# A change to a kernel

A Trainium2 kernel in raw Bass for eight cores. Each change is traced through the code before it is run; then its result is given, and at the end why.

## The inputs

From the reference program:

~~~python
D_MODEL = 1024
BATCH = 8
SEQ = 2048
DEPTH = 4
N_META = 16
EXPAND = 2
D_INNER = EXPAND * D_MODEL
POOL_WINDOWS = (2, 4, 8, 16)
N_POOL_GROUPS = len(POOL_WINDOWS)
POOL_GROUP = D_INNER // N_POOL_GROUPS
GLA_HEADS = 4
GLA_DK_TOTAL = D_INNER // 2
GLA_DK = GLA_DK_TOTAL // GLA_HEADS
GLA_DV = D_INNER // GLA_HEADS
GATE_RANK = 16
GATE_TAU = 16.0
CHUNK = 64
EPS = 1e-6
N_POOL_LAYERS = (DEPTH + 1) // 2
N_GLA_LAYERS = DEPTH // 2
GLA_IN = 2 * GLA_DK_TOTAL + 2 * D_INNER + GATE_RANK
kernel_name = "hybrid_pool_gla_meta_trunk"
def setup_inputs(seed: int = 0) -> dict:
    key = jax.random.key(seed)
    ks = jax.random.split(key, 16)
    f32 = jnp.float32
    nrm = lambda k, shape, s: jax.random.normal(k, shape, f32) * s
    return {
        "x": nrm(ks[0], (BATCH, SEQ, D_MODEL), 1.0),
        "meta": nrm(ks[1], (N_META, D_MODEL), 1.0),
        "final_norm": 1.0 + nrm(ks[2], (D_MODEL,), 0.02),
        "pool_norm": 1.0 + nrm(ks[3], (N_POOL_LAYERS, D_MODEL), 0.02),
        "pool_w_in": nrm(ks[4], (N_POOL_LAYERS, D_MODEL, 2 * D_INNER), D_MODEL ** -0.5),
        "pool_w_grp": nrm(ks[5], (N_POOL_LAYERS, N_POOL_GROUPS, POOL_GROUP, POOL_GROUP), POOL_GROUP ** -0.5),
        "pool_scale": 1.0 + nrm(ks[6], (N_POOL_LAYERS, D_INNER), 0.02),
        "pool_w_out": nrm(ks[7], (N_POOL_LAYERS, D_INNER, D_MODEL), D_INNER ** -0.5),
        "gla_norm": 1.0 + nrm(ks[8], (N_GLA_LAYERS, D_MODEL), 0.02),
        "gla_w_in": nrm(ks[9], (N_GLA_LAYERS, D_MODEL, GLA_IN), D_MODEL ** -0.5),
        "gla_w_gate2": nrm(ks[10], (N_GLA_LAYERS, GATE_RANK, GLA_DK_TOTAL), GATE_RANK ** -0.5),
        "gla_b_gate": nrm(ks[11], (N_GLA_LAYERS, GLA_DK_TOTAL), 0.1),
        "gla_head_norm": 1.0 + nrm(ks[12], (N_GLA_LAYERS, D_INNER), 0.02),
        "gla_w_out": nrm(ks[13], (N_GLA_LAYERS, D_INNER, D_MODEL), D_INNER ** -0.5),
    }
~~~

## The kernel

This version passes the check below. Parts that the changes do not touch are left out, as marked.

~~~python
from contextlib import ExitStack
import numpy as np
import concourse.bass as bass
import concourse.mybir as mybir
from concourse.bass_utils import run_bass_kernel_spmd
F32 = mybir.dt.float32
BF16 = mybir.dt.bfloat16
AF = mybir.ActivationFunctionType
ALU = mybir.AluOpType
D = 1024
SEQ = 2048
NMETA = 16
L = SEQ + NMETA
# ... lines 14 to 17 left out
GROUPS = ((0, 3, 2, 1), (1, 3, 2, 0))
OPEN = 3
BLOCKS = [(0, 144)] + [(144 + 256 * k, 256) for k in range(7)] + [(1936, 128)]
NB = len(BLOCKS)
CHUNKS = [[(0, 16), (16, 128)]] + [[(0, 128), (128, 128)]] * 7 + [[(0, 128)]]
FIRST = [0] + [2 * b for b in range(1, NB)]
T = [(li, g, b) for li in range(4) for g in range(4) for b in range(NB)]
NT = len(T)
# ... lines 26 to 29 left out
    def up(self, key, by=1):
        self.n += by
        assert key not in self.val and (self.seen is None or self.seen[key] == self.n)
        self.val[key] = self.n
        return self.sem, by
    def at(self, key):
        return self.sem, (1 if self.seen is None else self.seen[key])
def is_pool(t):
    return 0 <= t < NT and T[t][0] % 2 == 0
# ... lines 39 to 48 left out
OUT_AT = {}
for _t in range(NT):
    OUT_AT.setdefault(_t + lag(_t), []).append(_t)
def norm_of(t, d):
    for u in (t - d, t - d - 1):
        if 0 <= u < NT and T[u][1] == 3 and lag(u) == t - d - u + 1:
            return T[u][0] + 1, T[u][2]
    return None
# ... lines 57 to 65 stand in the diff
def folds(t, half):
    if not 0 <= t < NT:
        return None
    li, g, b = T[t]
    ui = 4 * li + g + 1
# ... lines 71 to 76 left out
    li, g, b = T[t]
    ui = 4 * li + g + 1
# ... lines 79 to 89 left out
def host_consts():
    c = np.zeros((128, 512), np.float32)
    c[:, 0:128] = c[:, 128:256] = np.triu(np.ones((128, 128), np.float32))
    inv = np.ones((4, 16), np.float32)
    for g, w in enumerate(WINS):
        for t in range(16):
            inv[g, t] = float(w) / min(t + 1, w)
    c[:, 256:320] = inv.reshape(1, 64)
    c[:, 320:336] = (np.arange(128)[:, None] % 32 <= np.arange(16)[None, :])
    return c
def program(nc, seen):
# ... lines 101 to 106 stand in the diff
    wg2p = dt("wg2p", [2, 128, 1024])
    cst = dt("cst", [128, 512])
    out = nc.dram_tensor("out", [128, 8 * SEQ], F32, kind="ExternalOutput").ap()
    es = ExitStack()
# ... lines 111 to 117 stand in the diff
    tri4 = sb("tri4", [128, 16], BF16)
    seg = sb("seg", [128, 512], BF16)
    ones = sb("ones", [128, 128], BF16)
    invw = sb("invw", [128, 64], F32)
    vec = sb("vec", [128, 80], F32)
    nbias = sb("nbias", [128, 16], F32)
    gT = sb("gT", [128, 40], F32)
    epsc = sb("epsc", [128, 1], F32)
# ... lines 126 to 134 stand in the diff
    base = nc.sbuf_base - ARENA
    over = lambda name, lo, dtype, shape: nc.alloc_sbuf_tensor_at(name, shape, dtype, offset=base + lo)
# ... lines 137 to 159 left out
    PS = [E(nc.psum_tensor("ps%d" % i, [128, 512], F32)) for i in range(8)]
    SIG = {}
    def signal(name):
        SIG[name] = Signal(E(nc.semaphore(name)), None if seen is None else seen[name])
        return SIG[name]
    consts_set, consts_in, seg_set, wglr_in = [signal(k) for k in ("consts_set", "consts_in", "seg_set", "wglr_in")]
    x_in = [signal("x_in%d" % b) for b in range(NB)]
    stored = [signal("stored%d" % b) for b in range(NB)]
# ... lines 168 to 170 left out
    z_full, u_full, out_full, fold_full, stat_full, rank_full = [signal(k) for k in ("z_full", "u_full", "out_full", "fold_full", "stat_full", "rank_full")]
    gate_full, k_full, q_full, v_full, att_full, core_full, kv_full, row_full = [
        signal(k) for k in ("gate_full", "k_full", "q_full", "v_full", "att_full", "core_full", "kv_full", "row_full")]
    sig_step, u_out, fold_out, sq_done, sqh_done, rstd_step, rank_out = [
        signal(k) for k in ("sig_step", "u_out", "fold_out", "sq_done", "sqh_done", "rstd_step", "rank_out")]
    gate_exp, gate_ln, ek_done, eq_done, v_out, sb_done, o2_done, rs_step = [
        signal(k) for k in ("gate_exp", "gate_ln", "ek_done", "eq_done", "v_out", "sb_done", "o2_done", "rs_step")]
    y_gated, f_step, added, hn_done, sz_gated, am_done, k_done, q_done, s_done, yt_done, scan_done = [
        signal(k) for k in ("y_gated", "f_step", "added", "hn_done", "sz_gated", "am_done", "k_done", "q_done", "s_done", "yt_done", "scan_done")]
    halo, chain, sums, sql_done, os_step, y_scaled, el_done = [
        signal(k) for k in ("halo", "chain", "sums", "sql_done", "os_step", "y_scaled", "el_done")]
# ... lines 182 to 194 stand in the diff
    def lo_of(t):
        return NMETA if T[t][0] == 3 and T[t][2] == 0 else 0
# ... lines 197 to 220 left out
    def out_bank(now, gg):
        if is_pool(now):
            return 4 + (4 * now + gg) % 3
        if now >= NT:
            return (6, 2, 4, 3)[gg]
        if T[now][2] == NB - 1:
            return (4, 6, 7, 2)[gg]
        return ((6, 2, 7, 4) if summed(now) or scaled(now) or T[now][1] == 3 else (6, 7, 4, 2))[gg]
    def k_bank(t):
# ... lines 230 to 237 stand in the diff
            for s, key in left[b]:
                h.wait_ge(*s.at(key))
            left[b] = list(drained)
            return PS[b]
        def z(t, halves=(0, 1)):
            li, g, b = T[t]
            ui, s = 4 * li + g, g % 2
            c0, n = BLOCKS[b]
            pool = li % 2 == 0
            if by_token(t):
# ... lines 248 to 254 stand in the diff
                    ins.then_inc(*z_full.up((t, c)))
                return
            for k in halves:
                if b == 0:
# ... lines 259 to 265 stand in the diff
                    for kc in range(8):
                        w = (Wt[s][1][:, :].rearrange("p (k kc n) -> p k kc n", k=2, kc=8)[:, k, kc, f * 128:(f + 1) * 128] if pool else
                             Wt[s][2][:, :].rearrange("p (kc n) -> p kc n", kc=8)[:, kc, (2 * k + f) * 128:(2 * k + f + 1) * 128])
                        ins = h.matmul(pz[:, f, :], lhsT=w, rhs=hnT[:, kc, c0:c0 + n], start=kc == 0, stop=kc == 7)
                ins.then_inc(*z_full.up((t, k)))
        def u(t):
            li, g, b = T[t]
            ui, s = 4 * li + g, g % 2
            c0, n = BLOCKS[b]
            Wc = Wt[s][0][:, :].rearrange("p (kc n) -> p kc n", kc=8)
            for k in range(2):
# ... lines 277 to 283 stand in the diff
                    for kc in range(8):
                        ins = h.matmul(pu[:, f, :], lhsT=Wc[:, kc, (2 * k + f) * 128:(2 * k + f + 1) * 128], rhs=hnT[:, kc, c0:c0 + n],
                                       start=kc == 0, stop=kc == 7)
                ins.then_inc(*u_full.up((t, k)))
        def outp(t, now):
            li, g, b = T[t]
            ui, s = 4 * li + g, g % 2
            n, lo = BLOCKS[b][1], lo_of(t)
            w = n - lo
            Wo = Wt[s][2 if li % 2 == 0 else 3][:, :].rearrange("p (oc n) -> p oc n", oc=4)
            if b == 0:
                for q in range(4):
                    h.wait_ge(*(w_in[s][2][q].at((ui, "o")) if li % 2 == 0 else wo_scaled.at((ui, q))))
            if by_token(t):
                for landed in outputs_in(t):
# ... lines 299 to 307 stand in the diff
                        ins = h.matmul(po[:, f, :], lhsT=Wo[:, kc, (2 * gg + f) * 128:(2 * gg + f + 1) * 128], rhs=Y[t % 3][:, kc, lo:n],
                                       start=kc == 0, stop=kc == 3)
                ins.then_inc(*out_full.up((t, gg)))
        def fold(ui, mt, p):
# ... lines 312 to 314 left out
            if mt == 0:
                for q in ((2, 3) if ui == 0 else (0, 1)):
                    h.wait_ge(*w_in[1 if ui == 0 else s][2][q].at((ui, "g")))
            if mt % 4 == 0:
                for q in range(2):
                    h.wait_ge(*w_in[s][3][mt // 2 + q].at((ui, "u")))
            bank(p, (fold_out, (ui, mt)))
            for fc in range(4):
# ... lines 323 to 339 stand in the diff
                    ins = h.matmul(PS[p][32 * q:32 * q + 32, 0:n], lhsT=Wglr[:, 2 * q + e_, :], rhs=hnT[:, 2 * q + e_, c0:c0 + n], start=e_ == 0, stop=e_ == 1)
            ins.then_inc(*rank_full.up(lb))
        def gates(t):
            li, g, b = T[t]
            c0, n = BLOCKS[b]
# ... lines 345 to 350 left out
            for dc in range(2):
                ins = h.matmul(pg[:, dc, :], lhsT=wg2[:, (g % 2) * 256 + dc * 128:(g % 2) * 256 + (dc + 1) * 128], rhs=glrT[:, c0:c0 + n], start=True, stop=True)
            ins.then_inc(*gate_full.up(t))
        def qk(t, which):
            li, g, b = T[t]
            ui, s = 4 * li + g, g % 2
            c0, n = BLOCKS[b]
            i = GW[which]
            Wm = Wt[s][0][:, 2048 * i:2048 * i + 2048].rearrange("p (kc n) -> p kc n", kc=8)
            if b == 0:
# ... lines 361 to 367 stand in the diff
            for dc in range(2):
                for kc in range(8):
                    ins = h.matmul(pq[:, dc, :], lhsT=Wm[:, kc, dc * 128:(dc + 1) * 128], rhs=hnT[:, kc, c0:c0 + n], start=kc == 0, stop=kc == 7)
            ins.then_inc(*(k_full if which == "k" else q_full).up(t))
        def v(t, c):
            li, g, b = T[t]
            ui, s = 4 * li + g, g % 2
            c0 = BLOCKS[b][0] + CHUNKS[b][c][0]
# ... lines 376 to 409 left out
        def core(t, c):
# ... lines 411 to 427 left out
            for ec in range(4):
                ins = h.matmul(po[:, ec, :], lhsT=vb[gc % 3][:, ec * 128:(ec + 1) * 128], rhs=am[par][:, o:o + m], start=True, stop=first)
                if not first:
                    for dc in range(2):
                        ins = h.matmul(po[:, ec, :], lhsT=Sb[(gc + 1) % 2][dc][:, ec * 128:(ec + 1) * 128], rhs=qe[par][:, dc, o:o + m], start=False, stop=dc == 1)
            ins.then_inc(*core_full.up((t, c)))
        def rows(t):
            n, lo = BLOCKS[T[t][2]][1], lo_of(t)
            h.wait_ge(*os_step.at((t, len(CHUNKS[T[t][2]]) - 1, 1)))
            bank(5, (rs_step, (t, 0)))
            h.matmul(PS[5][:, lo:n], lhsT=ones[:], rhs=os_[:, lo:n], start=True, stop=True).then_inc(*row_full.up(t))
        h.wait_ge(*consts_set.at("ones"))
        for _ in range(72):
            h.matmul(PS[0][:, 0:128], lhsT=ones[:], rhs=ones[:], start=True, stop=True)
# ... lines 442 to 458 stand in the diff
            if is_pool(t):
                if rb:
                    rank(rb, 3)
# ... lines 462 to 469 stand in the diff
                    outp(t0, t)
# ... lines 471 to 516 left out
    def scalar(h):
# ... lines 518 to 541 left out
        def u_evict(t, k):
# ... lines 543 to 552 left out
            for f in range(2):
                h.activation(out=U[t % 2][:, 2 * k + f, 16:16 + n], in_=pu[:, f, :], func=AF.Copy,
                             scale=pscale(li // 2, GROUPS[li // 2][g] * 4 + 2 * k + f)).then_inc(*u_out.up((t, 2 * k + f)))
        def fold_evict(ui, mt, p):
            h.wait_ge(*fold_full.at((ui, mt)))
# ... lines 558 to 582 stand in the diff
            h.activation(out=r, in_=r, func=AF.Exp, scale=-0.5).then_inc(*rstd_step.up(lb + (1,)))
        def rank_evict(lb, p):
            c0, n = BLOCKS[lb[1]]
            h.wait_ge(*rank_full.at(lb))
            h.activation(out=glrT[:, c0:c0 + n], in_=PS[p][:, 0:n], func=AF.Copy).then_inc(*rank_out.up(lb))
# ... lines 588 to 637 left out
        def row_a(t):
            n, lo = BLOCKS[T[t][2]][1], lo_of(t)
            h.wait_ge(*row_full.at(t))
            h.activation(out=rs[:, lo:n], in_=PS[5][:, lo:n], func=AF.Ln, scale=1.0 / 512, bias=epsc[:, 0:1]).then_inc(*rs_step.up((t, 0)))
        def row_b(t):
            n, lo = BLOCKS[T[t][2]][1], lo_of(t)
            h.wait_ge(*rs_step.at((t, 0)))
            h.activation(out=rs[:, lo:n], in_=rs[:, lo:n], func=AF.Exp, scale=-0.5).then_inc(*rs_step.up((t, 1)))
        squares((0, 0))
# ... lines 647 to 684 stand in the diff
                gates1(t + 1)
            if is_pool(t):
# ... lines 687 to 689 left out
                    rank_evict(rb, 3)
# ... lines 691 to 698 stand in the diff
                if is_gla(t + 1):
# ... lines 700 to 740 left out
    def vector(h):
        def gate_y(t, k):
# ... lines 743 to 749 stand in the diff
            n, w = BLOCKS[b][1], win(t)
# ... lines 751 to 753 left out
            if w == 2:
                h.wait_ge(*y_gated.at((t, 1)))
                h.scalar_tensor_tensor(out=y, in0=F[:, :, 16:16 + n], scalar=0.5, in1=y, op0=ALU.mult, op1=ALU.mult).then_inc(*f_step.up((t, "y")))
                return
            if b == 0:
# ... lines 759 to 762 left out
                h.tensor_tensor(out=F[:, :, 16:32], in0=F[:, :, 16:32], in1=iw, op=ALU.mult).then_inc(*f_step.up((t, "first")))
                h.wait_ge(*f_step.at((t, "first")))
            h.scalar_tensor_tensor(out=F[:, :, 16:16 + n], in0=F[:, :, 16:16 + n], scalar=1.0 / w, in1=U[t % 2][:, :, 16:16 + n],
                                   op0=ALU.mult, op1=ALU.subtract).then_inc(*f_step.up((t, "f")))
# ... lines 767 to 790 stand in the diff
            h.wait_ge(*gate_ln.at(t))
            if t == 9 * 4:
                h.wait_ge(*seg_set.at(0))
            if is_gla(t - 1):
                h.wait_ge(*el_done.at((t - 1, len(CHUNKS[T[t - 1][2]]) - 1)))
                h.wait_ge(*q_done.at(t - 1))
            if n == 256:
                h.tensor_tensor_scan(out=Eq[:, :, :].rearrange("p a b -> p (a b)"), data0=seg[:, :], data1=la[:, :, :].rearrange("p a b -> p (a b)"),
                                     initial=0.0, op0=ALU.mult, op1=ALU.add).then_inc(*scan_done.up(t))
# ... lines 800 to 804 left out
        def gate_sz(t, k):
# ... lines 806 to 809 left out
            if by_token(t):
# ... lines 811 to 814 left out
                h.tensor_tensor(out=zt[k][:, :], in0=PS[k][:, :], in1=s, op=ALU.mult).then_inc(*sz_gated.up((t, k)))
# ... lines 816 to 822 stand in the diff
            n = BLOCKS[b][1]
# ... lines 824 to 874 left out
        def gate_out(t, c):
# ... lines 876 to 878 left out
            if by_token(t):
                h.wait_ge(*rt_step.at((t, c, 1)))
                h.wait_ge(*sz_gated.at((t, c)))
                h.scalar_tensor_tensor(out=yT[c][:, :], in0=PS[5][:, :], scalar=rt[:, c:c + 1], in1=zt[c][:, :],
                                       op0=ALU.mult, op1=ALU.mult).then_inc(*yt_done.up((t, c)))
# ... lines 884 to 889 left out
                    h.wait_ge(*landed)
# ... lines 891 to 925 stand in the diff
            if early and not (is_pool(t) and lb):
                mean(t - 1)
            if is_pool(t):
                if lb:
                    normalize(lb, range(8))
# ... lines 931 to 946 stand in the diff
                    scale_k(t + 1)
                    scale_q(t + 1)
# ... lines 949 to 965 stand in the diff
                for t0, gg in adds[1:]:
                    add(t0, gg, out_bank(t, gg))
                if len(CHUNKS[T[t][2]]) > 1:
                    state(t, 1)
                if is_gla(t + 1) and T[t][2] < NB - 1:
# ... lines 971 to 991 stand in the diff
        return {2: "d" if T[t][2] else "d0", 4: 1, 8: 2, 16: 3}[win(t)]
    def chain_out(t):
# ... lines 994 to 996 left out
        if w == 8:
# ... lines 998 to 1017 stand in the diff
            p, col = (POOL_PART if (ui // 4) % 2 == 0 else GLA_PART)[what]
            h.dma_start(out=Wt[s][p][:, 1024 * q:1024 * q + 1024],
                        in_=wpack[ui][:, col + 1024 * q:col + 1024 * q + 1024]).then_inc(*w_in[s][p][q].up((ui, what), 16))
# ... lines 1021 to 1094 left out
        def row_sums(t, c):
# ... lines 1096 to 1101 left out
            h.tensor_tensor(out=o2s[:, :, 0:m], in0=o2[:, 0:2, 0:m], in1=o2[:, 2:4, 0:m], op=ALU.add).then_inc(*os_step.up((t, c, 0)))
            h.wait_ge(*os_step.at((t, c, 0)))
            h.tensor_tensor(out=os_[:, o:o + m], in0=o2s[:, 0, 0:m], in1=o2s[:, 1, 0:m], op=ALU.add).then_inc(*os_step.up((t, c, 1)))
# ... lines 1105 to 1111 stand in the diff
        for q in range(2):
            h.dma_start(out=Wt[1][2][:, 2048 + 1024 * q:3072 + 1024 * q], in_=wpack[0][:, 1024 * q:1024 * q + 1024]).then_inc(*w_in[1][2][2 + q].up((0, "g"), 16))
        wload(0, "u", 0)
        wload(0, "u", 1)
        h.dma_start(out=hS[:, 8 * 144:8 * 400], in_=x[:, 8 * 144:8 * 400]).then_inc(*x_in[1].up(0, 16))
# ... lines 1117 to 1127 left out
        h.memset(seg[:, :].rearrange("p (s m) -> p s m", s=4)[:, :, 0:1], 0.0).then_inc(*seg_set.up(0))
        for t in range(OPEN):
# ... lines 1130 to 1140 stand in the diff
            if is_gla(t) and T[t][2] == 0:
                if t == 9 * 4:
                    h.wait_ge(*vec_in.at(0))
# ... lines 1144 to 1158 stand in the diff
                    split_low(h, lb)
                state(t, 0)
# ... lines 1161 to 1164 left out
                if sq:
                    norm_sums(h, sq)
                if len(CHUNKS[T[t][2]]) > 1:
# ... lines 1168 to 1175 stand in the diff
                    if li == 0:
                        h.dma_start(out=tri[:], in_=cst[:, 0:256]).then_inc(*tri_in.up(0, 16))
                        h.dma_start(out=tri4[:], in_=cst[:, 320:336]).then_inc(*tri4_in.up(0, 16))
                    else:
                        h.wait_ge(*gate_full.at(9 * 8 - 1))
                    h.dma_start(out=Wglr[:, :, :], in_=wglrp[li // 2].rearrange("p (kc n) -> p kc n", kc=8)).then_inc(*wglr_in.up(li // 2, 16))
                    for k in range(2):
                        h.dma_start(out=wg2[:, k * 256:(k + 1) * 256], in_=wg2p[li // 2][:, k * 256:(k + 1) * 256]).then_inc(*wg2_in[k].up((li + 1, k), 16))
                if li % 2 == 1 and g < 2 and b == 7:
# ... lines 1185 to 1199 stand in the diff
                h.wait_ge(*k_done.at(tk))
                if is_gla(tk - 2):
                    pb = T[tk - 2][2]
                    h.wait_ge(*kv_full.at((tk - 2, 1, 1) if pb < NB - 1 else (tk - 3, 1, 1)))
                for dc in range(2):
                    if b == 0:
                        for i in range(2):
                            h.dma_start_transpose(out=kd[par][:, dc, i:i + 1, :], in_=keys_of(tk, dc, i)).then_inc(*kd_in[par][dc][i].up(tk, 16))
# ... lines 1208 to 1227 stand in the diff
        pe(h)
# ... lines 1229 to 1248 left out
def prep_inputs(x, meta, final_norm, pool_norm, pool_w_in, pool_w_grp, pool_scale, pool_w_out,
# ... lines 1250 to 1255 left out
    for li in range(4):
# ... lines 1257 to 1280 left out
    for j in range(2):
# ... lines 1282 to 1284 left out
        wglrp[j, :, :, 0:16] = gla_w_in[j][:, 6144:6160].reshape(8, 128, 16).transpose(1, 0, 2)
        for q in range(4):
# ... lines 1287 to 1306 stand in the diff
                             gla_norm, gla_w_in, gla_w_gate2, gla_b_gate, gla_head_norm, gla_w_out)
# ... lines 1308 to 1313 left out
~~~

## The check

Each version is built for the chip and then run in the instruction-level simulator with its race detector on. The run must end, and the outputs must be finite and agree with the reference within bounds. A version can fail by a data race, a semaphore race, a deadlock, NaN or inf, wrong values, a read of memory that it has not written, or a refusal by the build. The simulator fills memory that was never written with NaN and refuses most reads of bytes that still belong to an earlier tile.

## Change 1, to the kernel above

~~~diff
--- before.py
+++ after.py
@@ -57,9 +57,18 @@
 def squared(t):
     return (0, t + 2) if OPEN <= t <= NB - 3 else norm_of(t, 2)
 def summed(t):
-    return (0, t + 2) if OPEN <= t <= NB - 3 else norm_of(t, 3)
+    lb = norm_of(t, 3)
+    return lb if lb and lb[1] == 0 else None
 def scaled(t):
-    return (0, t + 1) if OPEN < t <= NB - 2 else norm_of(t, 4)
+    lb = norm_of(t, 4)
+    return lb if lb and lb[1] == 0 else None
+def leveled(t):
+    if OPEN <= t <= NB - 3:
+        return 0, t + 2
+    lb = norm_of(t, 3)
+    return lb if lb and lb[1] > 0 else None
+def pieces(t):
+    return 2 if T[t][2] == NB - 1 else 4
 def ranked(t):
     lb = norm_of(t, 5)
     return lb if lb and lb[0] % 2 == 1 else None
@@ -101,6 +110,7 @@
     dt = lambda name, shape: nc.dram_tensor(name, shape, F32, kind="ExternalInput").ap()
     x = dt("x", [128, 8 * L])
     gainT = dt("gainT", [128, 40])
+    growp = dt("growp", [5, 128, 1024])
     wpack = dt("wpack", [16, 128, 16384])
     vecp = dt("vecp", [128, 80])
     wglrp = dt("wglrp", [2, 128, 8 * 32])
@@ -111,7 +121,8 @@
     E = es.enter_context
     sb = lambda name, shape, dtype: E(nc.sbuf_tensor(name, shape, dtype))
     hS = sb("h", [128, 8 * L], F32)
-    hB = [hS[:, 8 * c0:8 * (c0 + n)].rearrange("p (k n) -> p k n", k=8) for c0, n in BLOCKS]
+    hB = hS[:, 0:8 * 144].rearrange("p (k n) -> p k n", k=8)
+    hR = [hS[:, 8 * 144 + 1024 * i:8 * 144 + 1024 * i + 1024] for i in range(15)]
     hnT = sb("hnT", [128, 8, L], BF16)
     Wt = [[sb("W%d%d" % (s, p), [128, 4096], BF16) for p in range(4)] for s in range(2)]
     tri = sb("tri", [128, 256], BF16)
@@ -126,9 +137,14 @@
     Wglr = sb("Wglr", [128, 8, 32], BF16)
     wg2 = sb("wg2", [128, 512], BF16)
     glrT = sb("glrT", [128, L], BF16)
-    sqA = sb("sqA", [128, 4, 256], F32)
-    sqh = [sb("sqh%d" % i, [128, 256], BF16) for i in range(2)]
-    sql = [sb("sql%d" % i, [128, 256], BF16) for i in range(2)]
+    grow = sb("grow", [128, 1024], F32)
+    hn = [sb("hn%d" % i, [128, 1024], BF16) for i in range(2)]
+    nb_ = nc.sbuf_base - 4096
+    sqA = nc.alloc_sbuf_tensor_at("sqA", [128, 4, 144], F32, offset=nb_)
+    sqh = nc.alloc_sbuf_tensor_at("sqh", [128, 144], BF16, offset=nb_ + 2304)
+    sql = nc.alloc_sbuf_tensor_at("sql", [128, 144], BF16, offset=nb_ + 2592)
+    nsq = sb("nsq", [128, 2], F32)
+    nrt = sb("nrt", [128, 2], F32)
     sg = [sb("sg%d" % i, [128, 2, 256], F32) for i in range(2)]
     Y = [sb("Y%d" % i, [128, 4, 256], BF16) for i in range(3)]
     arena = sb("arena", [128, ARENA // 4], F32)
@@ -182,13 +198,28 @@
     kd_in = [[[signal("kd_in%d%d%d" % (p, dc, i)) for i in range(2)] for dc in range(2)] for p in range(2)]
     y_in = [[signal("y_in%d%d" % (p, c)) for c in range(2)] for p in range(2)]
     wo_scaled, rt_step = [signal(k) for k in ("wo_scaled", "rt_step")]
-    sums_end, sql_end = signal("sums_end"), signal("sql_end")
-    sums_of = lambda lb: sums_end if lb in ((4, 7), (4, 8)) else sums
-    sql_of = lambda lb: sql_end if lb in ((4, 7), (4, 8)) else sql_done
+    nsq_done, nrt_step, hn_row, grow_in = [signal(k) for k in ("nsq_done", "nrt_step", "hn_row", "grow_in")]
+    hn_in = [signal("hn_in%d" % c) for c in range(2)]
     pscale = lambda j, c: vec[:, 16 * j + c:16 * j + c + 1]
     hnorm = lambda j, c: vec[:, 32 + 16 * j + c:32 + 16 * j + c + 1]
     iview = lambda p, n: PS[p][:, 0:2 * n].rearrange("p (f m) -> p f m", f=2)
     wu = lambda s: Wt[s][3][:, :].rearrange("p (q fc n) -> p q fc n", q=2, fc=4)
+    def tiles_in(b):
+        return [(c, hR[2 * (b - 1) + c]) for c in range(len(CHUNKS[b]))]
+    def hn_ready(h, li, b):
+        if b == 0:
+            h.wait_ge(*hn_done.at((li, 0, 7)))
+        else:
+            for c in range(len(CHUNKS[b])):
+                h.wait_ge(*hn_in[c].at((li, b)))
+    def out_end(t):
+        return out_full.at((t, pieces(t) - 1))
+    def hn_prev(li, b, c):
+        if b > 1 and c < len(CHUNKS[b - 1]):
+            return li, b - 1
+        if b > 1:
+            return li, b - 2
+        return (li - 1, 8 - c) if li else None
     def todo(t):
         li, g, b = T[t]
         return [(c, o, m) for c, (o, m) in enumerate(CHUNKS[b]) if not (li == 3 and b == 0 and c == 0)]
@@ -230,8 +261,6 @@
         return 6 if T[t][2] == 0 and is_gla(t - 1) else 0
     def normed_late(t):
         return is_gla(t) and not by_token(t)
-    def stat_bank(lb):
-        return {(4, 6): 0, (4, 7): 1}.get(lb, 7)
     def pe(h):
         left = {b: [] for b in range(8)}
         def bank(b, *drained):
@@ -248,7 +277,7 @@
                 Wz = Wt[s][2][:, :].rearrange("p (kc n) -> p kc n", kc=8)
                 for c, (o, m) in enumerate(CHUNKS[b]):
                     if g == 0:
-                        h.wait_ge(*hn_done.at((li, b, 7)))
+                        hn_ready(h, li, b)
                     bank(c, (sz_gated, (t, c)))
                     for kc in range(8):
                         ins = h.matmul(PS[c][:, :], lhsT=hnT[:, kc, c0 + o:c0 + o + m], rhs=Wz[:, kc, :], start=kc == 0, stop=kc == 7)
@@ -259,7 +288,7 @@
                     for q in ((2 * k, 2 * k + 1) if pool else range(4)):
                         h.wait_ge(*w_in[s][1 if pool else 2][q].at((ui, "z")))
                 if g == 0:
-                    h.wait_ge(*hn_done.at((li, b, 7)))
+                    hn_ready(h, li, b)
                 bank(k, (y_gated, (t, k)) if pool else (sz_gated, (t, k)))
                 pz = iview(k, n)
                 for f in range(2):
@@ -277,7 +306,7 @@
                 if b == 0:
                     h.wait_ge(*fold_out.at((ui, 7)))
                 if g == 0:
-                    h.wait_ge(*hn_done.at((li, b, 7)))
+                    hn_ready(h, li, b)
                 bank(2 + k, (u_out, (t, 2 * k + 1)))
                 pu = iview(2 + k, n)
                 for f in range(2):
@@ -299,9 +328,15 @@
                     h.wait_ge(*landed)
             else:
                 h.wait_ge(*(f_step.at((t, "y")) if li % 2 == 0 else y_scaled.at(t)))
-            for gg in range(4):
+            for gg in range(pieces(t)):
                 p = out_bank(now, gg)
                 bank(p, (added, (t, gg)))
+                if b > 0:
+                    o = CHUNKS[b][gg // 2][0]
+                    for kc in range(4):
+                        ins = h.matmul(PS[p][:, :], lhsT=Y[t % 3][:, kc, o:o + 128], rhs=Wo[:, kc, 512 * (gg % 2):512 * (gg % 2) + 512], start=kc == 0, stop=kc == 3)
+                    ins.then_inc(*out_full.up((t, gg)))
+                    continue
                 po = PS[p][:, 0:2 * w].rearrange("p (f m) -> p f m", f=2)
                 for f in range(2):
                     for kc in range(4):
@@ -323,17 +358,16 @@
                 ins = h.matmul(PS[p][:, :], lhsT=wu(s)[:, mt // 4, fc, (mt % 4) * 128:(mt % 4 + 1) * 128], rhs=wgv[:, fc, :], start=fc == 0, stop=fc == 3)
             ins.then_inc(*fold_full.up((ui, mt)))
         def stat(lb):
-            p = stat_bank(lb)
-            n = BLOCKS[lb[1]][1]
-            h.wait_ge(*sql_of(lb).at(lb))
-            bank(p, (hn_done, lb + (7,)))
-            h.matmul(PS[p][:, 0:n], lhsT=ones[:], rhs=sqh[lb[1] % 2][:, 0:n], start=True, stop=False)
-            h.matmul(PS[p][:, 0:n], lhsT=ones[:], rhs=sql[lb[1] % 2][:, 0:n], start=False, stop=True).then_inc(*stat_full.up(lb))
+            n = BLOCKS[0][1]
+            h.wait_ge(*sql_done.at(lb))
+            bank(7, (hn_done, lb + (7,)))
+            h.matmul(PS[7][:, 0:n], lhsT=ones[:], rhs=sqh[:, 0:n], start=True, stop=False)
+            h.matmul(PS[7][:, 0:n], lhsT=ones[:], rhs=sql[:, 0:n], start=False, stop=True).then_inc(*stat_full.up(lb))
         def rank(lb, p):
             c0, n = BLOCKS[lb[1]]
             if lb[1] == 0:
                 h.wait_ge(*wglr_in.at(lb[0] // 2))
-            h.wait_ge(*hn_done.at(lb + (7,)))
+            hn_ready(h, *lb)
             bank(p, (rank_out, lb))
             for e_ in range(2):
                 for q in range(4):
@@ -361,7 +395,7 @@
                 for q in range(2):
                     h.wait_ge(*w_in[s][0][2 * i + q].at((ui, "k")))
             if g == 0:
-                h.wait_ge(*hn_done.at((li, b, 7)))
+                hn_ready(h, li, b)
             p = k_bank(t) if which == "k" else 1
             bank(p, (k_done if which == "k" else q_done, t))
             pq = iview(p, n)
@@ -442,17 +476,13 @@
         stat((0, 0))
         for mt in range(8):
             fold(0, mt, mt % 4)
-        stat((0, 1))
         u(0)
         u(1)
         z(0)
-        stat((0, 2))
         z(1)
         u(2)
         outp(0, 2)
-        z(2, (0,))
-        stat((0, 3))
-        z(2, (1,))
+        z(2)
         outp(1, 2)
         for t in range(OPEN, NT + FLUSH):
             lb, rb = summed(t), ranked(t)
@@ -462,8 +492,6 @@
                 if folds(t, 0):
                     fold(*folds(t, 0), 3)
                 z(t, (0,))
-                if t == OPEN:
-                    stat((0, OPEN + 1))
                 z(t, (1,))
                 u(t)
                 for t0 in OUT_AT.get(t, []):
@@ -558,25 +586,42 @@
             h.activation(out=Wt[ui % 2][0][:, mt * 512:(mt + 1) * 512], in_=PS[p][:, :], func=AF.Copy).then_inc(*fold_out.up((ui, mt)))
         def squares(lb):
             li, b = lb
-            c0, n = BLOCKS[b]
-            hf = hnT[:, :, c0:c0 + n].bitcast(F32).rearrange("p (k a) m -> p k a m", a=2)
+            if b > 0:
+                for c, tile in tiles_in(b):
+                    if li == 0:
+                        h.wait_ge(*x_in[b].at(0))
+                    else:
+                        h.wait_ge(*added.at((TLAST(li, b), 2 * c + 1)))
+                    if b == 1:
+                        h.wait_ge(*stat_full.at((li, 0)))
+                    elif li < 4:
+                        h.wait_ge(*hn_free(hn_prev(li, b, c), c))
+                    h.activation(out=hn[c][:, :], in_=tile, func=AF.Square, accum_out=nsq[:, c:c + 1]).then_inc(*nsq_done.up(lb + (c,)))
+                m = len(CHUNKS[b])
+                h.wait_ge(*nsq_done.at(lb + (m - 1,)))
+                pb = hn_prev(li, b, 0)
+                if pb:
+                    h.wait_ge(*hn_row.at(pb + (len(CHUNKS[pb[1]]) - 1,)))
+                h.activation(out=nrt[:, 0:m], in_=nsq[:, 0:m], func=AF.Ln, scale=1.0 / D, bias=epsc[:, 0:1]).then_inc(*nrt_step.up(lb + (0,)))
+                h.wait_ge(*nrt_step.at(lb + (0,)))
+                h.activation(out=nrt[:, 0:m], in_=nrt[:, 0:m], func=AF.Exp, scale=-0.5).then_inc(*nrt_step.up(lb + (1,)))
+                return
+            n = BLOCKS[0][1]
+            hf = hnT[:, :, 0:n].bitcast(F32).rearrange("p (k a) m -> p k a m", a=2)
             if li == 0:
-                h.wait_ge(*x_in[b].at(0))
+                h.wait_ge(*x_in[0].at(0))
             else:
-                h.wait_ge(*added.at((TLAST(li, b), 3)))
-            if sq_prev(lb):
-                h.wait_ge(*sql_of(sq_prev(lb)).at(sq_prev(lb)))
-            h.activation(out=sqA[:, :, 0:n], in_=hB[b][:, 0:4, :], func=AF.Square).then_inc(*sq_done.up(lb + (0,)))
-            h.activation(out=hf, in_=hB[b][:, 4:8, :].rearrange("p k (a m) -> p k a m", a=2), func=AF.Square).then_inc(*sq_done.up(lb + (1,)))
+                h.wait_ge(*added.at((TLAST(li, 0), 3)))
+                for c in range(2):
+                    h.wait_ge(*hn_free((li - 1, 8 - c), c))
+            h.activation(out=sqA[:, :, 0:n], in_=hB[:, 0:4, :], func=AF.Square).then_inc(*sq_done.up(lb + (0,)))
+            h.activation(out=hf, in_=hB[:, 4:8, :].rearrange("p k (a m) -> p k a m", a=2), func=AF.Square).then_inc(*sq_done.up(lb + (1,)))
         def high(lb):
-            n = BLOCKS[lb[1]][1]
-            h.wait_ge(*sums_of(lb).at(lb + (2,)))
-            if lb[1] > 1 or lb[0] > 0:
-                pb = (lb[0], lb[1] - 2) if lb[1] > 1 else (lb[0] - 1, 7 + lb[1])
-                h.wait_ge(*stat_full.at(pb if pb[1] % 2 == lb[1] % 2 else (pb[0], 8)))
-            h.activation(out=sqh[lb[1] % 2][:, 0:n], in_=sqA[:, 0, 0:n], func=AF.Copy).then_inc(*sqh_done.up(lb))
+            n = BLOCKS[0][1]
+            h.wait_ge(*sums.at(lb + (2,)))
+            h.activation(out=sqh[:, 0:n], in_=sqA[:, 0, 0:n], func=AF.Copy).then_inc(*sqh_done.up(lb))
         def rstd(lb):
-            r = PS[stat_bank(lb)][:, 0:BLOCKS[lb[1]][1]]
+            r = PS[7][:, 0:BLOCKS[lb[1]][1]]
             h.wait_ge(*stat_full.at(lb))
             h.activation(out=r, in_=r, func=AF.Ln, scale=1.0 / D, bias=epsc[:, 0:1]).then_inc(*rstd_step.up(lb + (0,)))
             h.wait_ge(*rstd_step.at(lb + (0,)))
@@ -647,38 +692,26 @@
         high((0, 0))
         h.wait_ge(*consts_set.at("eps"))
         rstd((0, 0))
-        for mt in range(4):
-            fold_evict(0, mt, mt)
         squares((0, 1))
-        fold_evict(0, 4, 0)
-        fold_evict(0, 5, 1)
-        high((0, 1))
-        fold_evict(0, 6, 2)
-        fold_evict(0, 7, 3)
-        rstd((0, 1))
+        for mt in range(8):
+            fold_evict(0, mt, mt % 4)
+        squares((0, 2))
         u_evict(0, 0)
         u_evict(0, 1)
-        squares((0, 2))
         u_evict(1, 0)
         u_evict(1, 1)
-        high((0, 2))
+        squares((0, 3))
         sig(0, 0)
-        rstd((0, 2))
         sig(0, 1)
         sig(1, 0)
         sig(1, 1)
-        squares((0, 3))
+        squares((0, 4))
         u_evict(2, 0)
         u_evict(2, 1)
-        high((0, 3))
-        rstd((0, 3))
         sig(2, 0)
         sig(2, 1)
-        squares((0, 4))
         for t in range(OPEN, NT + FLUSH):
             sq, lb, nb, rb = squared(t), summed(t), scaled(t), ranked(t)
-            if t == OPEN:
-                high((0, OPEN + 1))
             if nb:
                 rstd(nb)
             if is_gla(t + 1) and not is_gla(t - 1):
@@ -691,8 +724,6 @@
                 if folds(t, 0):
                     fold_evict(*folds(t, 0), 3)
                 sig(t, 0)
-                if t == OPEN:
-                    rstd((0, OPEN + 1))
                 sig(t, 1)
                 if lb:
                     high(lb)
@@ -743,7 +774,7 @@
             n = BLOCKS[T[t][2]][1]
             h.wait_ge(*sig_step.at((t, k, 2)))
             if k == 0 and t > 2:
-                h.wait_ge(*out_full.at((t - 3, 3)))
+                h.wait_ge(*out_end(t - 3))
             h.tensor_tensor(out=Y[t % 3][:, 2 * k:2 * k + 2, 0:n], in0=iview(k, n), in1=sg[k][:, :, 0:n], op=ALU.mult).then_inc(*y_gated.up((t, k)))
         def mean(t):
             li, g, b = T[t]
@@ -767,24 +798,38 @@
             h.wait_ge(*f_step.at((t, "f")))
             h.tensor_tensor(out=y, in0=F[:, :, 16:16 + n], in1=y, op=ALU.mult).then_inc(*f_step.up((t, "y")))
         def add(t, gg, p):
-            n, lo = BLOCKS[T[t][2]][1], lo_of(t)
-            hh = hB[T[t][2]][:, 2 * gg:2 * gg + 2, lo:n]
+            b = T[t][2]
+            if b > 0:
+                hh = hR[2 * (b - 1) + gg // 2][:, 512 * (gg % 2):512 * (gg % 2) + 512]
+                h.wait_ge(*out_full.at((t, gg)))
+                h.tensor_tensor(out=hh, in0=hh, in1=PS[p][:, :], op=ALU.add).then_inc(*added.up((t, gg)))
+                return
+            n, lo = BLOCKS[b][1], lo_of(t)
+            hh = hB[:, 2 * gg:2 * gg + 2, lo:n]
             po = PS[p][:, 0:2 * (n - lo)].rearrange("p (f m) -> p f m", f=2)
             h.wait_ge(*out_full.at((t, gg)))
             h.tensor_tensor(out=hh, in0=hh, in1=po, op=ALU.add).then_inc(*added.up((t, gg)))
         def normalize(lb, kcs):
             li, b = lb
-            c0, n = BLOCKS[b]
+            n = BLOCKS[0][1]
             h.wait_ge(*rstd_step.at(lb + (1,)))
             if lb == (0, 0):
                 h.wait_ge(*consts_in.at(0))
-            a0 = NMETA if li == 4 and b == 0 else 0
+            a0 = NMETA if li == 4 else 0
             for kc in kcs:
-                dst = hnT[:, kc, c0:c0 + n] if li < 4 else hB[b][:, kc, a0:n]
-                h.scalar_tensor_tensor(out=dst, in0=hB[b][:, kc, a0:n], scalar=gT[:, li * 8 + kc:li * 8 + kc + 1], in1=PS[stat_bank(lb)][:, a0:n],
+                dst = hnT[:, kc, 0:n] if li < 4 else hB[:, kc, a0:n]
+                h.scalar_tensor_tensor(out=dst, in0=hB[:, kc, a0:n], scalar=gT[:, li * 8 + kc:li * 8 + kc + 1], in1=PS[7][:, a0:n],
                                        op0=ALU.mult, op1=ALU.mult).then_inc(*hn_done.up(lb + (kc,)))
-        def sums_dve(lb):
-            norm_sums(h, lb)
+        def level(lb, cs=(0, 1)):
+            li, b = lb
+            for c, tile in tiles_in(b):
+                if c not in cs:
+                    continue
+                h.wait_ge(*nrt_step.at(lb + (1,)))
+                if b == 1 and c == 0:
+                    h.wait_ge(*grow_in.at(li))
+                h.scalar_tensor_tensor(out=hn[c][:, :] if li < 4 else tile, in0=tile, scalar=nrt[:, c:c + 1], in1=grow[:, :],
+                                       op0=ALU.mult, op1=ALU.mult).then_inc(*hn_row.up(lb + (c,)))
         def scan(t):
             b = T[t][2]
             n = BLOCKS[b][1]
@@ -816,7 +861,7 @@
                 return
             h.wait_ge(*sig_step.at((t, k, 2)))
             if k == 0:
-                h.wait_ge(*out_full.at((t - 3, 3)))
+                h.wait_ge(*out_end(t - 3))
             h.tensor_tensor(out=Y[t % 3][:, 2 * k:2 * k + 2, 0:n], in0=iview(k, n), in1=sg[k][:, :, 0:n], op=ALU.mult).then_inc(*sz_gated.up((t, k)))
         def mask(t):
             b = T[t][2]
@@ -891,35 +936,29 @@
             h.tensor_tensor(out=yt[:, :, o:o + m], in0=po, in1=Y[t % 3][:, :, o:o + m], op=ALU.mult).then_inc(*yt_done.up((t, c)))
         h.memset(ones[:], 1.0).then_inc(*consts_set.up("ones"))
         h.memset(epsc[:], EPS).then_inc(*consts_set.up("eps"))
-        for b in range(2):
-            sums_dve((0, b))
-            split_low(h, (0, b))
-            normalize((0, b), range(8))
+        norm_sums(h, (0, 0))
+        split_low(h, (0, 0))
+        normalize((0, 0), range(8))
+        level((0, 1))
         h.wait_ge(*vec_in.at(0))
         h.tensor_scalar(out=nbias[:], in0=vec[:, 64:80], scalar1=-1.0, scalar2=None, op0=ALU.mult).then_inc(*nbias_set.up(0))
-        sums_dve((0, 2))
-        split_low(h, (0, 2))
+        level((0, 2))
         gate_y(0, 0)
-        normalize((0, 2), range(4))
         gate_y(0, 1)
-        normalize((0, 2), range(4, 8))
         mean(0)
+        level((0, 3))
         gate_y(1, 0)
         gate_y(1, 1)
-        for gg in range(2):
+        for gg in range(4):
             add(0, gg, out_bank(2, gg))
-        sums_dve((0, 3))
-        for gg in range(2, 4):
-            add(0, gg, out_bank(2, gg))
-        split_low(h, (0, 3))
         mean(1)
+        level((0, 4))
         for gg in range(4):
-            normalize((0, 3), range(2 * gg, 2 * gg + 2))
             add(1, gg, out_bank(2, gg))
         gate_y(2, 0)
         gate_y(2, 1)
         for t in range(OPEN, NT + FLUSH):
-            lb = scaled(t)
+            lb, vb_ = scaled(t), leveled(t)
             if is_gla(t + 1):
                 scan(t + 1)
             early = is_pool(t - 1) and (lag(t - 1) == 1 or is_gla(t))
@@ -931,16 +970,16 @@
                     if early:
                         mean(t - 1)
                 gate_y(t, 0)
-                if t == OPEN:
-                    normalize((0, OPEN + 1), range(4))
+                if vb_:
+                    level(vb_, (0,))
                 gate_y(t, 1)
-                adds = [(t0, gg) for t0 in OUT_AT.get(t, []) for gg in range(4)]
+                if vb_:
+                    level(vb_, (1,))
+                adds = [(t0, gg) for t0 in OUT_AT.get(t, []) for gg in range(pieces(t0))]
                 for i, (t0, gg) in enumerate(adds):
-                    if i == 2 and is_pool(t - 1) and not early:
+                    if i == len(adds) // 2 and is_pool(t - 1) and not early:
                         mean(t - 1)
                     add(t0, gg, out_bank(t, gg))
-                if t == OPEN:
-                    normalize((0, OPEN + 1), range(4, 8))
                 if not adds and is_pool(t - 1) and not early:
                     mean(t - 1)
                 if is_gla(t + 1):
@@ -949,17 +988,21 @@
             elif is_gla(t):
                 if lb:
                     normalize(lb, range(4))
+                if vb_:
+                    level(vb_, (0,))
                 mask(t)
                 gate_sz(t, 0)
                 if lb:
                     normalize(lb, range(4, 8))
+                if vb_:
+                    level(vb_, (1,))
                 gate_sz(t, 1)
                 state(t, 0)
                 if is_gla(t + 1):
                     scale_k(t + 1)
                 if is_gla(t + 1) and T[t][2] == NB - 1:
                     scale_q(t + 1)
-                adds = [(t0, gg) for t0 in OUT_AT.get(t, []) for gg in range(4)]
+                adds = [(t0, gg) for t0 in OUT_AT.get(t, []) for gg in range(pieces(t0))]
                 for t0, gg in adds[:1]:
                     add(t0, gg, out_bank(t, gg))
                 gate_out(t, 0)
@@ -971,21 +1014,16 @@
                     scale_q(t + 1)
                 if len(CHUNKS[T[t][2]]) > 1:
                     gate_out(t, 1)
-            elif t == NT:
-                normalize((4, 5), range(8))
-                for gg in range(4):
-                    add(t - 1, gg, out_bank(t, gg))
-                sums_dve((4, 7))
-                split_low(h, (4, 7))
-                sums_dve((4, 8))
-                normalize((4, 6), range(8))
-                split_low(h, (4, 8))
-                normalize((4, 7), range(8))
-                normalize((4, 8), range(8))
+            elif t >= NT:
+                for t0 in OUT_AT.get(t, []):
+                    for gg in range(pieces(t0)):
+                        add(t0, gg, out_bank(t, gg))
+                if vb_:
+                    level(vb_)
     def TLAST(li, b):
         return 36 * (li - 1) + 27 + b
-    def sq_prev(lb):
-        return (lb[0], lb[1] - 1) if lb[1] else ((lb[0] - 1, NB - 1) if lb[0] else None)
+    def hn_free(lb, c):
+        return hn_in[c].at(lb)
     def o2_prev(t, c):
         return (t, 0) if c and 0 in [i[0] for i in todo(t)] else None
     def last_chain(t):
@@ -998,20 +1036,19 @@
             return SB if T[t][2] % 2 else SA
         return SB
     def norm_sums(h, lb):
-        li, b = lb
-        c0, n = BLOCKS[b]
-        hf = hnT[:, :, c0:c0 + n].bitcast(F32).rearrange("p (k a) m -> p k a m", a=2)
+        n = BLOCKS[0][1]
+        hf = hnT[:, :, 0:n].bitcast(F32).rearrange("p (k a) m -> p k a m", a=2)
         qa = sqA[:, :, 0:n].rearrange("p k (a m) -> p k a m", a=2)
         h.wait_ge(*sq_done.at(lb + (1,)))
-        h.tensor_tensor(out=qa, in0=qa, in1=hf, op=ALU.add).then_inc(*sums_of(lb).up(lb + (0,)))
-        h.wait_ge(*sums_of(lb).at(lb + (0,)))
-        h.tensor_tensor(out=sqA[:, 0:2, 0:n], in0=sqA[:, 0:2, 0:n], in1=sqA[:, 2:4, 0:n], op=ALU.add).then_inc(*sums_of(lb).up(lb + (1,)))
-        h.wait_ge(*sums_of(lb).at(lb + (1,)))
-        h.tensor_tensor(out=sqA[:, 0, 0:n], in0=sqA[:, 0, 0:n], in1=sqA[:, 1, 0:n], op=ALU.add).then_inc(*sums_of(lb).up(lb + (2,)))
+        h.tensor_tensor(out=qa, in0=qa, in1=hf, op=ALU.add).then_inc(*sums.up(lb + (0,)))
+        h.wait_ge(*sums.at(lb + (0,)))
+        h.tensor_tensor(out=sqA[:, 0:2, 0:n], in0=sqA[:, 0:2, 0:n], in1=sqA[:, 2:4, 0:n], op=ALU.add).then_inc(*sums.up(lb + (1,)))
+        h.wait_ge(*sums.at(lb + (1,)))
+        h.tensor_tensor(out=sqA[:, 0, 0:n], in0=sqA[:, 0, 0:n], in1=sqA[:, 1, 0:n], op=ALU.add).then_inc(*sums.up(lb + (2,)))
     def split_low(h, lb):
-        n = BLOCKS[lb[1]][1]
+        n = BLOCKS[0][1]
         h.wait_ge(*sqh_done.at(lb))
-        h.tensor_tensor(out=sql[lb[1] % 2][:, 0:n], in0=sqA[:, 0, 0:n], in1=sqh[lb[1] % 2][:, 0:n], op=ALU.subtract).then_inc(*sql_of(lb).up(lb))
+        h.tensor_tensor(out=sql[:, 0:n], in0=sqA[:, 0, 0:n], in1=sqh[:, 0:n], op=ALU.subtract).then_inc(*sql_done.up(lb))
     def pool(h):
         def wload(ui, what, q):
             s = ui % 2
@@ -1105,7 +1142,7 @@
         def load_weights(t):
             for ui, what, q in loads(t):
                 if ui > 1:
-                    h.wait_ge(*out_full.at((9 * (ui - 2) + NB - 1, 3)))
+                    h.wait_ge(*out_end(9 * (ui - 2) + NB - 1))
                 if what == "o" and (ui // 4) % 2 == 0 or ui == 1 and what == "g":
                     h.wait_ge(*fold_full.at((ui if what == "o" else 0, 7)))
                 wload(ui, what, q)
@@ -1130,11 +1167,9 @@
             load_weights(t)
             halo_copy(t)
             chain_sums(t)
-        norm_sums(h, (0, OPEN + 1))
         for t in range(OPEN, NT + FLUSH):
             sq, lb = squared(t), summed(t)
-            if t == OPEN:
-                split_low(h, (0, OPEN + 1))
+            sq = sq if sq and sq[1] == 0 else None
             if normed_late(t - 1):
                 scale_y(t - 1)
             load_weights(t)
@@ -1144,15 +1179,13 @@
                 for q in range(4):
                     scale_wo(t, q)
             if is_pool(t):
-                if sq and t < NB:
-                    norm_sums(h, sq)
                 halo_copy(t)
                 if is_gla(t + 1):
                     keep_el(t + 1)
                 if lb:
                     split_low(h, lb)
                 chain_sums(t)
-                if sq and t >= NB:
+                if sq:
                     norm_sums(h, sq)
             elif is_gla(t):
                 if lb:
@@ -1168,8 +1201,6 @@
                     state(t, 1)
                 if normed_late(t):
                     row_sums(t, 1)
-            elif t == NT:
-                split_low(h, lb)
             if 0 <= t < NT:
                 li, g, b = T[t]
                 if li % 2 == 0 and (g, b) == (1, 0):
@@ -1185,15 +1216,33 @@
                     h.wait_ge(*gate_full.at(t + 1))
                     h.dma_start(out=wg2[:, g * 256:(g + 1) * 256], in_=wg2p[li // 2][:, (g + 2) * 256:(g + 3) * 256]).then_inc(*wg2_in[g].up((li, g + 2), 16))
     def sync(h):
+        def level_out(lb):
+            li, b = lb
+            for c, tile in tiles_in(b):
+                h.wait_ge(*hn_row.at(lb + (c,)))
+                if li < 4:
+                    c0 = BLOCKS[b][0] + CHUNKS[b][c][0]
+                    h.dma_start_transpose(out=hnT[:, :, c0:c0 + 128], in_=hn[c][:, :]).then_inc(*hn_in[c].up(lb, 16))
+                else:
+                    o0 = 8 * 128 + 1024 * (2 * (b - 1) + c)
+                    h.dma_start(out=out[:, o0:o0 + 1024], in_=tile).then_inc(*stored[b].up(c, 16))
+            if b == NB - 1 and li < 4:
+                h.dma_start(out=grow[:], in_=growp[li + 1]).then_inc(*grow_in.up(li + 1, 16))
         h.dma_start(out=gT[:], in_=gainT[:, :]).then_inc(*consts_in.up(0, 16))
         h.dma_start(out=hS[:, 0:8 * 144], in_=x[:, 0:8 * 144]).then_inc(*x_in[0].up(0, 16))
+        h.dma_start(out=grow[:], in_=growp[0]).then_inc(*grow_in.up(0, 16))
         h.dma_start(out=vec[:], in_=vecp[:, :]).then_inc(*vec_in.up(0, 16))
         h.dma_start(out=invw[:], in_=cst[:, 256:320]).then_inc(*iw_in.up(0, 16))
+        level_out((0, 1))
         for b in range(3, NB):
             c0, n = BLOCKS[b]
             h.wait_ge(*(w_in[0][2][0].at((0, "o")) if b == 3 else w_in[0][2][3].at((0, "o")) if b == 4 else x_in[b - 2].at(0)))
             h.dma_start(out=hS[:, 8 * c0:8 * (c0 + n)], in_=x[:, 8 * c0:8 * (c0 + n)]).then_inc(*x_in[b].up(0, 16))
+            if 4 <= b < 7:
+                level_out((0, b - 2))
         for t in range(NT + FLUSH):
+            if leveled(t):
+                level_out(leveled(t))
             if is_gla(t + 1) and T[t + 1][2] < NB - 1:
                 tk = t + 1
                 par, b = tk % 2, T[tk][2]
@@ -1208,20 +1257,17 @@
                     else:
                         h.dma_start_transpose(out=kd[par][:, dc, :, :], in_=ke[par][:, dc, :]).then_inc(*kd_in[par][dc][0].up(tk, 16))
             if by_token(t):
-                h.wait_ge(*out_full.at((t - 3, 3)))
+                h.wait_ge(*out_end(t - 3))
                 for c, (o, m) in enumerate(CHUNKS[T[t][2]]):
                     h.wait_ge(*yt_done.at((t, c)))
                     h.dma_start_transpose(out=Y[t % 3][:, :, o:o + m], in_=yT[c][:, :]).then_inc(*y_in[t % 2][c].up(t, 16))
             lb = scaled(t)
             if lb and lb[0] == 4:
-                b = lb[1]
-                c0, n = BLOCKS[b]
-                a0 = max(c0, NMETA)
+                n = BLOCKS[0][1]
                 h.wait_ge(*hn_done.at(lb + (7,)))
-                h.dma_start(out=out[:, 8 * (a0 - NMETA):8 * (c0 + n - NMETA)].rearrange("p (k n) -> p k n", k=8),
-                            in_=hB[b][:, :, a0 - c0:n]).then_inc(*stored[b].up(0, 16))
+                h.dma_start(out=out[:, 0:8 * (n - NMETA)].rearrange("p (k n) -> p k n", k=8), in_=hB[:, :, NMETA:n]).then_inc(*stored[0].up(0, 16))
         for b in range(NB):
-            h.wait_ge(*stored[b].at(0))
+            h.wait_ge(*stored[b].at(len(CHUNKS[b]) - 1 if b else 0))
     block = E(nc.Block())
     @block.tensor
     def _(h):
@@ -1287,20 +1333,21 @@
             wg2p[j, 32 * q:32 * q + 16] = gla_w_gate2[j]
     norms = [f(pool_norm)[0], f(gla_norm)[0], f(pool_norm)[1], f(gla_norm)[1], f(final_norm).reshape(-1)]
     gainT = np.concatenate([g.reshape(8, 128).T for g in norms], axis=1)
-    shared = {"gainT": np.ascontiguousarray(gainT), "cst": host_consts(),
+    growp = np.stack([np.broadcast_to(g.reshape(1, 1024), (128, 1024)) for g in norms])
+    shared = {"gainT": np.ascontiguousarray(gainT), "growp": np.ascontiguousarray(growp), "cst": host_consts(),
               "wpack": wp, "vecp": vecp, "wglrp": wglrp.reshape(2, 128, 256), "wg2p": wg2p}
     xs, mt = f(x), f(meta)
     xr = []
     for b in range(xs.shape[0]):
-        full = np.concatenate([mt, xs[b]], axis=0).T.reshape(8, 128, L).transpose(1, 0, 2)
-        xr.append(np.ascontiguousarray(np.concatenate([full[:, :, c0:c0 + n].reshape(128, 8 * n) for c0, n in BLOCKS], axis=1)))
+        full = np.concatenate([mt, xs[b]], axis=0)
+        first = full[0:144].T.reshape(8, 128, 144).transpose(1, 0, 2).reshape(128, 8 * 144)
+        rest = full[144:].reshape(15, 128, 1024).transpose(1, 0, 2).reshape(128, 15 * 1024)
+        xr.append(np.ascontiguousarray(np.concatenate([first, rest], axis=1)))
     return shared, xr
 def tokens_of(o):
-    parts = []
-    for c0, n in BLOCKS:
-        a, b = max(c0, NMETA) - NMETA, c0 + n - NMETA
-        parts.append(o[:, 8 * a:8 * b].reshape(128, 8, b - a))
-    return np.concatenate(parts, axis=2).transpose(2, 1, 0).reshape(SEQ, D)
+    first = o[:, 0:1024].reshape(128, 8, 128).transpose(2, 1, 0).reshape(128, D)
+    rest = o[:, 1024:].reshape(128, 15, 1024).transpose(1, 0, 2).reshape(1920, D)
+    return np.concatenate([first, rest], axis=0)
 def kernel(x, meta, final_norm, pool_norm, pool_w_in, pool_w_grp, pool_scale, pool_w_out,
            gla_norm, gla_w_in, gla_w_gate2, gla_b_gate, gla_head_norm, gla_w_out, _cores=8):
     shared, xr = prep_inputs(x, meta, final_norm, pool_norm, pool_w_in, pool_w_grp, pool_scale, pool_w_out,
~~~

### Trace

1. Hunks in order.
 - `summed`/`scaled` are limited to block 0; `leveled` and `pieces` are new.
 - `growp` is a new input. `hB` covers block 0 only, and `hR` is 15 token-major [128,1024] tiles of `hS`.
 - `grow`, `hn[0..1]`, `nsq`, `nrt` are new; `sqA`, `sqh`, `sql` now lie over `hn`.
 - Signals `nsq_done`, `nrt_step`, `hn_row`, `grow_in`, `hn_in[c]` are added; `sums_end` and `sql_end` go.
 - PE: `hn_ready` replaces `hn_done` waits, `outp` is token-major for b>0, `stat` is block 0 on bank 7.
 - Scalar: `squares` gains an accumulator path, and the prelude is reordered.
 - Vector: `add`, `level` and the flush branch change. Pool: norm sums for block 0 only.
 - Sync: `level_out` transposes or stores. The host packing follows.

2. Layout. `hS` has 8·2064 = 16512 columns; 1152 + 15·1024 = 16512. Block 1 loads columns 8·144 to 8·400, which is `hR[0]` and `hR[1]`; block 8 starts at 8·1936 = 15488 = 1152 + 14·1024, so `hR[14]`. The host's `rest` is 1920 rows in 15 tiles. Stores use `8 * 128 + 1024 * (2 * (b - 1) + c)`, which `tokens_of` inverts. These agree.

3. Overlay. The two `hn` tensors are 2048 bytes each, so `nc.sbuf_base - 4096` is the start of `hn0`. `sqA` takes 4·144·4 = 2304 bytes, `sqh` 288 to 2592, `sql` 288 to 2880; all fit in 4096. Can block 0's squares overwrite a row still being transposed? `squares((li,0))` waits `hn_free((li - 1, 8 - c), c)`: `hn_in[0]` at block 8 and `hn_in[1]` at block 7, the last users of each tile. Can block 1 overwrite `sqh`? Its path waits `stat_full.at((li, 0))`, incremented by the matmul that reads `sql`, after the one that reads `sqh`; `sqA`'s last reader precedes `sql_done`. Closed both ways.

4. Space. Old squares took 4096+1024+1024 = 6144 bytes; new buffers take 4096+4096+16 = 8208. Growth is about 2 KiB; the total cannot be formed because `ARENA` and lines 137 to 159 are left out.

5. `nsq` and `nrt` are single. Trip (0,2): Square into `hn[0]` waits `hn_in[0]` at (0,1). Ln waits `nsq_done` of the last tile and `hn_row.at((0,1,1))`, so the vector engine has finished reading the old `nrt`. Exp waits `nrt_step` 0, hence Ln has read `nsq` before the next Square is issued. Trip (1,1): `hn_prev` gives (0,8), and `hn_row` (0,8,0) exists since block 8 has one tile. Trip (4,2): no `hn_free` wait, but `level` at li=4 writes `tile`, so no DMA reads `hn`. The read-after-write on one engine has its semaphores.

6. Is `hn_in[c]` ever incremented by two DMAs in flight? DMA (li,b,c) follows `hn_row`, which follows `nrt_step`, which follows a Square that waited on the previous `hn_in[c]`; at b=1 the wait was made in `squares((li,0))`. So increments are serial, and partial counts of 16 cannot mix. `stored[b]` may have two DMAs outstanding, but only `at(len(CHUNKS[b]) - 1)`, the sum of 32, is waited on.

7. The Trainium skill's DMA page says transposes on two streams in flight together corrupt each other. `hn`, `kd` and `yT` transposes are all issued in `sync`, one stream. The element is 2 bytes, the destination is SBUF, and an offset of 144·2 = 288 bytes is a multiple of 32.

8. `hnT` write-after-read. The transpose for layer li+1 comes after `added.at((TLAST(li, b), 2 * c + 1))`, which needs `out_full` of that g=3 step; PE matmuls complete in program order, so that step's own reads of `hnT` are finished.

9. `outp`, b>0: piece gg takes chunk gg//2 and columns 512·(gg%2); the output is [128,512] F32, exactly one bank, kc=0 starting it. Block 8 has two pieces. `out_end` replaces the old key 3 in `gate_y`, `gate_sz`, `load_weights` and `sync`, so key (t,1) is used there. `bank(p, (added, (t, gg)))` covers reuse, e.g. now=2: banks 6,4,5,6, the fourth waiting on the first.

10. `grow`: reloaded after `hn_row` of (li,8,0), the last reader, and `level` waits `grow_in.at(li)` at b=1, c=0. The last index is `growp[4]` of 5. At (0,1) the DMA is queued in `sync` before `level_out((0, 1))`.

11. Prelude deadlock? Sync: x0, grow, `level_out((0,1))`, x3, x4, `level_out((0,2))`, x5, `level_out((0,3))`, x6, `level_out((0,4))`, x7, x8. Scalar `squares((0,2))` needs `hn_in` (0,1), from vector `level((0,1))`, which needs `squares((0,1))`. `squares((0,3))` needs x3, and `hn_in` (0,2) from `level((0,2))`, placed before `gate_y(0,0)`, so no `sig` is involved. `squares((0,4))` needs `level((0,3))`, after `gate_y(0,*)` and `mean(0)`, whose `sig(0,*)` precede it on scalar. `level((0,4))` follows the `add(0)` calls; PE reaches `outp(0, 2)` after `u(2)`, whose banks need only `u_evict(1,*)`, already past. None needs x7 or x8. No cycle.

12. Loop t=3 to 6: `squared(3)` and `leveled(3)` are both (0,5). The vector engine meets `level` after `gate_y(3,0)`; the squares wait on `hn_in` (0,4), from the prelude. Their place on scalar is in left-out lines. If they come before `sig`, nothing of iteration 3 is needed; if after, `sig(3,*)` needs no `level` of iteration 3. Either order ends. t=6: (0,8) needs x8, queued before the sync loop.

13. Later: squares of block b at t wait on `hn_in` of b-1, leveled at t. In a pool iteration `level` needs `gate_y(t,0)` and `gate_y(t,1)`, i.e. `sig(t,*)`. In a GLA one, the second piece follows `gate_sz(t, 0)`. Would scalar reach squares before `sig(t,0)`? The GLA scalar order is left out; the old squares there waited on `sql_done` of b-1, made after `high` at the same t, so for t past the first blocks they already had to stand behind `high`. In the pool branch `high` is printed after `sig(t, 1)`. The GLA position rests on unseen code and gives no printed failure.

14. Flush. `leveled` for (4,8) with lag 1 falls at NT+2. The old sync stored by `scaled`, up to NT+3, and waited on `stored[8]`, so the loop already reached that far. The new branch `elif t >= NT` adds and then levels; `sync` calls `level_out` at the same t. Every `stored` increment is produced.

15. Operands: `scalar_tensor_tensor` takes an SBUF tile, a [128,1] `nrt` scalar and `grow`, all from partition 0. The Trainium skill's ScalarE page allows an accumulator output on ACTIVATE; `nsq` is written before Ln reads it. `epsc` is waited on before `squares((0, 1))`.

16. No printed line gives a fault. The riskiest access is `hn` shared by Square, `level`, the transpose and block 0's `sqA`; it is closed by `hn_free((li - 1, 8 - c), c)` and `stat_full.at((li, 0))`. The remaining risk is a cycle through the unseen GLA scalar order, or space. The forecast is a pass.

Verdict before the run: it passes the check (chance of passing: 73 in 100).

### Result

The version passed the check.

## Why change 1 passed

A near version failed with a semaphore race:

~~~text
SemaphoreRace: SP (I-30031) waits for semaphore $119 stored6 >= 16, which can be met by SP (I-30011) (incremented it to 16) and also by SP (I-30013) (incremented it to 32): on hardware the wait may pass after either.
~~~

From that version to this one:

~~~diff
--- before.py
+++ after.py
@@ -1268,6 +1268,5 @@
                 h.dma_start(out=out[:, 0:8 * (n - NMETA)].rearrange("p (k n) -> p k n", k=8), in_=hB[:, :, NMETA:n]).then_inc(*stored[0].up(0, 16))
         for b in range(NB):
-            for c in range(len(CHUNKS[b]) if b else 1):
-                h.wait_ge(*stored[b].at(c))
+            h.wait_ge(*stored[b].at(len(CHUNKS[b]) - 1 if b else 0))
     block = E(nc.Block())
     @block.tensor
~~~

The near version broke at the end of `sync`. For blocks 1 to 7, `level_out` at `li == 4` issues two stores on one semaphore, `.then_inc(*stored[b].up(c, 16))`. Its `h.wait_ge(*hn_row.at(lb + (c,)))` orders only the issue of each store after `level`; nothing makes the second store wait for the first to land.

The passing line waits once per block, `stored[b].at(len(CHUNKS[b]) - 1 if b else 0)`. That is 32 for two-tile blocks, which needs both increments, and 16 for blocks 0 and 8, which store once.

The near version walked `for c in range(len(CHUNKS[b]) if b else 1)`, so it waited for 16 and then for 32. The message is that first wait: `stored6 >= 16` can be met by I-30011 (to 16) or I-30013 (to 32). From the code these are block 6's two stores.

The rule that fails the near version, that a wait must not also be met by an increment ordered neither after the wait nor after the increments it counts, fits the message. The DMA skill page agrees: two DMAs in flight on one semaphore make a partial count say nothing about the first. On a chip the later wait for 32 would still have held the end (not run).

The shared `hn` rows are kept apart by the `hn_free` waits, with `stat_full.at((li, 0))` between block 0's squares and block 1, and `hn_in[c]` never has two DMAs in flight.

The trace in hindsight. The forecast was right. Step 6 decided it: it saw two `stored[b]` DMAs outstanding and closed this with the single wait on `len(CHUNKS[b]) - 1`, the line the near version lacks. Recounted: 16512 columns, 2880 bytes of overlay, 8208 against 6144 bytes, banks 6, 4, 5, 6, and `leveled` for (4,8) at NT+2 with lag 1. Step 8 names the layer one too high: `TLAST(li, b)` is a g=3 step of layer li-1, and the wait on it in `squares((li, b))` stands before the transpose for layer li, not li+1; its conclusion holds. Step 4 (space total), step 12 (where scalar squares), step 13 (scalar's GLA order) and step 14 (the lag and the length of the flush) rested on left-out lines; the pass settles that the build had room and that no cycle arose in the simulator.

To carry over. When one store per block becomes several DMAs on the same semaphore with no completion wait between them, check that every wait on it asks for the full sum and none for a partial count.
